# Forgetting-attention phase: reordered staging schedule (sample stage moved early, one bank-7 job per step) and shifted output turn-back across PE, ACT, DVE and Pool

A Trainium2 kernel in raw Bass, reviewed for correctness before it was run.

## The reference

~~~python
import math
import jax, jax.numpy as jnp
from jax import lax
import numpy as np
D_MODEL = 1024
BATCH = 1
SEQ = 1024
DEPTH = 1
DEC_BATCH = 1
DEC_SEQ = 64
PAST_LEN = 2048
CHUNK = 64
HEAD_DIM = 64
SWA_HEADS = 8
SWA_KV_HEADS = 2
SWA_GROUP = SWA_HEADS // SWA_KV_HEADS
WINDOW = 128
WIN_CHUNKS = WINDOW // CHUNK
BAND = (WIN_CHUNKS + 1) * CHUNK
FOX_HEADS = 8
FOX_BLOCK = 128
N_BUCKETS = 32
MAX_DISTANCE = 128
D_FF = -(-8 * D_MODEL // (3 * 256)) * 256
EPS = 1e-6
NEG = -1e30
SCALE = HEAD_DIM ** -0.5
FORGET_BIAS = 3.0
QA_W = SWA_HEADS * HEAD_DIM
KVA_W = SWA_KV_HEADS * HEAD_DIM
FOX_W = FOX_HEADS * HEAD_DIM
F_OFF = QA_W + 2 * KVA_W + 3 * FOX_W
N_IN = F_OFF + FOX_HEADS + 2 * D_MODEL
kernel_name = 'hybrid_swa_sink_fox_stream_step'
def rmsnorm(x, g):
    xf = x.astype(jnp.float32)
    xf = xf * lax.rsqrt(jnp.mean(xf * xf, axis=-1, keepdims=True) + EPS)
    return (xf * g.astype(jnp.float32)).astype(x.dtype)
def t5_bucket(rel):
    half = N_BUCKETS // 2
    max_exact = half // 2
    ret = jnp.where(rel > 0, half, 0)
    n = jnp.abs(rel)
    nf = jnp.maximum(n, 1).astype(jnp.float32)
    large = max_exact + (jnp.log(nf / max_exact) / math.log(MAX_DISTANCE / max_exact)
                         * (half - max_exact)).astype(jnp.int32)
    large = jnp.minimum(large, half - 1)
    return ret + jnp.where(n < max_exact, n, large)
def t5_bias(rel_table, rel):
    b = rel_table[t5_bucket(rel)].astype(jnp.float32)
    b = b.reshape(rel.shape[0], rel.shape[1], SWA_KV_HEADS, SWA_GROUP)
    return jnp.transpose(b, (2, 3, 0, 1))
def in_proj(h, w_in, b_in):
    B, T, _ = h.shape
    z = jnp.einsum('btd,dn->btn', h, w_in) + b_in
    splits = [QA_W, QA_W + KVA_W, QA_W + 2 * KVA_W, QA_W + 2 * KVA_W + FOX_W,
              QA_W + 2 * KVA_W + 2 * FOX_W, F_OFF, F_OFF + FOX_HEADS, F_OFF + FOX_HEADS + D_MODEL]
    qa, ka, va, qb, kb, vb, fl, ga, gb = jnp.split(z, splits, axis=-1)
    qa = qa.reshape(B, T, SWA_KV_HEADS, SWA_GROUP, HEAD_DIM)
    ka = ka.reshape(B, T, SWA_KV_HEADS, HEAD_DIM)
    va = va.reshape(B, T, SWA_KV_HEADS, HEAD_DIM)
    qb = qb.reshape(B, T, FOX_HEADS, HEAD_DIM)
    kb = kb.reshape(B, T, FOX_HEADS, HEAD_DIM)
    vb = vb.reshape(B, T, FOX_HEADS, HEAD_DIM)
    lf = jax.nn.log_sigmoid(fl.astype(jnp.float32))
    return qa, ka, va, qb, kb, vb, lf, ga, gb
def sink_attention(q, k, v, bias, mask, sink):
    s = jnp.einsum('nqkgd,nskd->nkgqs', q, k).astype(jnp.float32) * SCALE + bias
    s = jnp.where(mask, s, NEG)
    sk = sink.astype(jnp.float32).reshape(SWA_KV_HEADS, SWA_GROUP)[None, :, :, None, None]
    m = jnp.maximum(jnp.max(s, axis=-1, keepdims=True), sk)
    p = jnp.exp(s - m)
    p = p / (jnp.sum(p, axis=-1, keepdims=True) + jnp.exp(sk - m))
    return jnp.einsum('nkgqs,nskd->nqkgd', p.astype(v.dtype), v)
def fox_attend(q, k, v, cq, ck, q_pos, k_pos):
    s = jnp.einsum('bqhd,bshd->bhqs', q, k).astype(jnp.float32) * SCALE
    s = s + jnp.transpose(cq, (0, 2, 1))[..., :, None] - jnp.transpose(ck, (0, 2, 1))[..., None, :]
    s = jnp.where(k_pos[None, :] <= q_pos[:, None], s, NEG)
    p = jax.nn.softmax(s, axis=-1)
    return jnp.einsum('bhqs,bshd->bqhd', p.astype(v.dtype), v)
def merge_and_ffn(x, ya, yb, ga, gb, w_oa, w_ob, w_out, g_ffn, w_gu, w_down):
    ya_d = jnp.einsum('bte,ed->btd', ya, w_oa)
    yb_d = jnp.einsum('bte,ed->btd', yb, w_ob)
    merged = jax.nn.sigmoid(ga) * ya_d + jax.nn.sigmoid(gb) * yb_d
    x = x + jnp.einsum('btd,de->bte', merged, w_out)
    h = rmsnorm(x, g_ffn)
    a, u = jnp.split(jnp.einsum('btd,df->btf', h, w_gu), 2, axis=-1)
    return x + jnp.einsum('btf,fd->btd', jax.nn.silu(a) * u, w_down)
def layer_prompt(x, g_mix, w_in, b_in, rel_table, sink, w_oa, w_ob, w_out, g_ffn, w_gu, w_down):
    B, T, _ = x.shape
    nC = T // CHUNK
    h = rmsnorm(x, g_mix)
    qa, ka, va, qb, kb, vb, lf, ga, gb = in_proj(h, w_in, b_in)
    q = qa.reshape(B * nC, CHUNK, SWA_KV_HEADS, SWA_GROUP, HEAD_DIM)
    pad = ((0, 0), (WIN_CHUNKS * CHUNK, 0), (0, 0), (0, 0))
    kp = jnp.pad(ka, pad).reshape(B, nC + WIN_CHUNKS, CHUNK, SWA_KV_HEADS, HEAD_DIM)
    vp = jnp.pad(va, pad).reshape(B, nC + WIN_CHUNKS, CHUNK, SWA_KV_HEADS, HEAD_DIM)
    kband = jnp.concatenate([kp[:, i:i + nC] for i in range(WIN_CHUNKS + 1)], axis=2)
    vband = jnp.concatenate([vp[:, i:i + nC] for i in range(WIN_CHUNKS + 1)], axis=2)
    kband = kband.reshape(B * nC, BAND, SWA_KV_HEADS, HEAD_DIM)
    vband = vband.reshape(B * nC, BAND, SWA_KV_HEADS, HEAD_DIM)
    j = jnp.arange(BAND, dtype=jnp.int32)
    i = jnp.arange(CHUNK, dtype=jnp.int32)
    bias = t5_bias(rel_table, (j[None, :] - WIN_CHUNKS * CHUNK) - i[:, None])
    kvalid = (jnp.arange(nC, dtype=jnp.int32)[:, None] * CHUNK + j[None, :] - WIN_CHUNKS * CHUNK) >= 0
    mask = jnp.broadcast_to(kvalid[None], (B, nC, BAND)).reshape(B * nC, 1, 1, 1, BAND)
    ya = sink_attention(q, kband, vband, bias, mask, sink).reshape(B, T, QA_W)
    c = jnp.cumsum(lf, axis=1)
    k_pos = jnp.arange(T, dtype=jnp.int32)
    def fox_block(bi):
        start = bi * FOX_BLOCK
        qs = lax.dynamic_slice_in_dim(qb, start, FOX_BLOCK, axis=1)
        cq = lax.dynamic_slice_in_dim(c, start, FOX_BLOCK, axis=1)
        q_pos = start + jnp.arange(FOX_BLOCK, dtype=jnp.int32)
        return fox_attend(qs, kb, vb, cq, c, q_pos, k_pos)
    yb = lax.map(fox_block, jnp.arange(T // FOX_BLOCK, dtype=jnp.int32))
    yb = jnp.transpose(yb, (1, 0, 2, 3, 4)).reshape(B, T, FOX_W)
    x = merge_and_ffn(x, ya, yb, ga, gb, w_oa, w_ob, w_out, g_ffn, w_gu, w_down)
    state = (ka[:, T - WINDOW:], va[:, T - WINDOW:], kb, vb, lf.astype(x.dtype))
    return x, state
def layer_sample(x, ck_a, cv_a, ck_b, cv_b, clf_b, g_mix, w_in, b_in, rel_table, sink,
                 w_oa, w_ob, w_out, g_ffn, w_gu, w_down):
    Bd, Tn, _ = x.shape
    h = rmsnorm(x, g_mix)
    qa, ka, va, qb, kb, vb, lf, ga, gb = in_proj(h, w_in, b_in)
    q_pos = PAST_LEN + jnp.arange(Tn, dtype=jnp.int32)
    ka_all = jnp.concatenate([ck_a, ka], axis=1)
    va_all = jnp.concatenate([cv_a, va], axis=1)
    ka_pos = jnp.concatenate([PAST_LEN - WINDOW + jnp.arange(WINDOW, dtype=jnp.int32), q_pos])
    bias = t5_bias(rel_table, ka_pos[None, :] - q_pos[:, None])
    qc = q_pos // CHUNK
    kc = ka_pos // CHUNK
    mask = ((kc[None, :] <= qc[:, None]) & (kc[None, :] >= qc[:, None] - WIN_CHUNKS))[None, None, None]
    ya = sink_attention(qa, ka_all, va_all, bias, mask, sink).reshape(Bd, Tn, QA_W)
    kb_all = jnp.concatenate([ck_b, kb], axis=1)
    vb_all = jnp.concatenate([cv_b, vb], axis=1)
    c = jnp.cumsum(jnp.concatenate([clf_b.astype(jnp.float32), lf], axis=1), axis=1)
    kb_pos = jnp.arange(PAST_LEN + Tn, dtype=jnp.int32)
    yb = fox_attend(qb, kb_all, vb_all, c[:, PAST_LEN:], c, q_pos, kb_pos).reshape(Bd, Tn, FOX_W)
    x = merge_and_ffn(x, ya, yb, ga, gb, w_oa, w_ob, w_out, g_ffn, w_gu, w_down)
    state = (ka_all[:, Tn:], va_all[:, Tn:], kb, vb, lf.astype(x.dtype))
    return x, state
def setup_inputs(seed: int = 0) -> dict:
    key = jax.random.key(seed)
    ks = jax.random.split(key, 20)
    f32 = jnp.float32
    def nrm(k, shape, scale):
        return jax.random.normal(k, shape, f32) * scale
    x_prompt = nrm(ks[0], (BATCH, SEQ, D_MODEL), 1.0)
    x_sample = nrm(ks[1], (DEC_BATCH, DEC_SEQ, D_MODEL), 1.0)
    cache_swa_k = nrm(ks[2], (DEPTH, DEC_BATCH, WINDOW, SWA_KV_HEADS, HEAD_DIM), 1.0)
    cache_swa_v = nrm(ks[3], (DEPTH, DEC_BATCH, WINDOW, SWA_KV_HEADS, HEAD_DIM), 1.0)
    cache_fox_k = nrm(ks[4], (DEPTH, DEC_BATCH, PAST_LEN, FOX_HEADS, HEAD_DIM), 1.0)
    cache_fox_v = nrm(ks[5], (DEPTH, DEC_BATCH, PAST_LEN, FOX_HEADS, HEAD_DIM), 1.0)
    cache_fox_logf = jax.nn.log_sigmoid(FORGET_BIAS + nrm(ks[6], (DEPTH, DEC_BATCH, PAST_LEN, FOX_HEADS), 0.3))
    g_mix = 1.0 + nrm(ks[7], (DEPTH, D_MODEL), 0.02)
    w_in = nrm(ks[8], (DEPTH, D_MODEL, N_IN), D_MODEL ** -0.5)
    w_in = w_in.at[:, :, F_OFF:F_OFF + FOX_HEADS].multiply(0.1)
    b_in = nrm(ks[9], (DEPTH, N_IN), 0.02).at[:, F_OFF:F_OFF + FOX_HEADS].add(FORGET_BIAS)
    rel_bias = nrm(ks[10], (N_BUCKETS, SWA_HEADS), 0.1)
    sinks = nrm(ks[11], (DEPTH, SWA_HEADS), 0.5)
    w_oa = nrm(ks[12], (DEPTH, QA_W, D_MODEL), QA_W ** -0.5)
    w_ob = nrm(ks[13], (DEPTH, FOX_W, D_MODEL), FOX_W ** -0.5)
    w_out = nrm(ks[14], (DEPTH, D_MODEL, D_MODEL), D_MODEL ** -0.5)
    g_ffn = 1.0 + nrm(ks[15], (DEPTH, D_MODEL), 0.02)
    w_gu = nrm(ks[16], (DEPTH, D_MODEL, 2 * D_FF), D_MODEL ** -0.5)
    w_down = nrm(ks[17], (DEPTH, D_FF, D_MODEL), D_FF ** -0.5)
    g_final = 1.0 + nrm(ks[18], (D_MODEL,), 0.02)
    return {'x_prompt': x_prompt, 'x_sample': x_sample,
            'cache_swa_k': cache_swa_k, 'cache_swa_v': cache_swa_v,
            'cache_fox_k': cache_fox_k, 'cache_fox_v': cache_fox_v, 'cache_fox_logf': cache_fox_logf,
            'g_mix': g_mix, 'w_in': w_in, 'b_in': b_in, 'rel_bias': rel_bias, 'sinks': sinks,
            'w_oa': w_oa, 'w_ob': w_ob, 'w_out': w_out, 'g_ffn': g_ffn, 'w_gu': w_gu,
            'w_down': w_down, 'g_final': g_final}
def reference(x_prompt, x_sample, cache_swa_k, cache_swa_v, cache_fox_k, cache_fox_v, cache_fox_logf,
              g_mix, w_in, b_in, rel_bias, sinks, w_oa, w_ob, w_out, g_ffn, w_gu, w_down, g_final):
    xp = x_prompt
    xs = x_sample
    p_ak, p_av, p_bk, p_bv, p_lf = [], [], [], [], []
    s_ak, s_av, s_bk, s_bv, s_lf = [], [], [], [], []
    for l in range(DEPTH):
        xp, (ak, av, bk, bv, lf) = layer_prompt(
            xp, g_mix[l], w_in[l], b_in[l], rel_bias, sinks[l],
            w_oa[l], w_ob[l], w_out[l], g_ffn[l], w_gu[l], w_down[l])
        p_ak.append(ak); p_av.append(av); p_bk.append(bk); p_bv.append(bv); p_lf.append(lf)
        xs, (ak, av, bk, bv, lf) = layer_sample(
            xs, cache_swa_k[l], cache_swa_v[l], cache_fox_k[l], cache_fox_v[l], cache_fox_logf[l],
            g_mix[l], w_in[l], b_in[l], rel_bias, sinks[l],
            w_oa[l], w_ob[l], w_out[l], g_ffn[l], w_gu[l], w_down[l])
        s_ak.append(ak); s_av.append(av); s_bk.append(bk); s_bv.append(bv); s_lf.append(lf)
    y_prompt = rmsnorm(xp, g_final)
    y_sample = rmsnorm(xs, g_final)
    return (y_prompt, y_sample,
            jnp.stack(p_ak), jnp.stack(p_av), jnp.stack(p_bk), jnp.stack(p_bv), jnp.stack(p_lf),
            jnp.stack(s_ak), jnp.stack(s_av), jnp.stack(s_bk), jnp.stack(s_bv), jnp.stack(s_lf))
_drawn_inputs = setup_inputs
def setup_inputs(seed=0):
    import zlib
    import numpy as np
    out = dict(_drawn_inputs(seed))
    spreads = {}
    factors = {'cache_fox_logf': 64.0,
     'g_mix': 2.847,
     'rel_bias': 8.0,
     'sinks': 64.0,
     'g_ffn': 3.899,
     'g_final': 8.402}
    for name, (base, spread) in spreads.items():
        noise = np.random.default_rng([zlib.crc32(name.encode()), seed]).standard_normal(out[name].shape)
        drawn = base * np.exp(spread * noise) if base else spread * noise
        out[name] = __import__('jax').numpy.asarray(drawn.astype(out[name].dtype))
    for name, factor in factors.items():
        out[name] = (out[name] * factor).astype(out[name].dtype)
    return out
~~~

## The kernel before

This version passed the check below.

Parts that the change does not touch are left out, as marked.

~~~python
from contextlib import ExitStack
import concourse.bass as bass
from concourse import mybir
F32 = mybir.dt.float32
F32R = mybir.dt.float32r
ALU = mybir.AluOpType
ACT = mybir.ActivationFunctionType
AX_X = mybir.AxisListType.X
P = 128
D = 1024
KD = D // P
SEQ, DEC, PAST = 1024, 64, 2048
T = SEQ + DEC
NPT = SEQ // P
NT = NPT + 1
HD = 64
CHUNK, WINDOW = 64, 128
FF = 2816
NFF = FF // P
EPS = 1e-6
NEG = -1e30
LOWEST = -3e38
SCALE = HD ** -0.5
N_BUCKETS, MAX_DISTANCE = 32, 128
QA, KA, VA, QB, KB, VB = 0, 4, 5, 6, 10, 14
NZ = 18
F_OFF = NZ * P
GATE_A = F_OFF + 8
GATE_B = GATE_A + D
N_IN = GATE_B + D
SP = (PAST + DEC) // 2
THIRDS = [(0, 384), (384, 768), (768, T)]
GROUPS = [(0, 4, 0, 512, [(0, 512)]), (4, 5, 512, 576, [(0, 288), (288, 576)])]
NG = 576
REL = 384
CH_B = 0
CH_G = [NZ, NZ + 98]
OFF_C, OFF_D, OFF_E, OFF_F, PER_GROUP = 0, 24, 32, 76, 98
def rows_of(t):
    return P if t < NPT else DEC
class Attention:
    def __init__(self, units, tail):
        self.units, self.tail = units, tail
        pieces = groups = 0
# ... lines 45 to 62 left out
def build_program(nc, x_prompt, x_sample, cache_swa_k, cache_swa_v, cache_fox_k, cache_fox_v, cache_fox_logf,
# ... lines 64 to 91 left out
    h_save = nc.dram_tensor("h_save", [2, P, KD, T], F32, kind="Internal").ap()
    negc_d = nc.dram_tensor("negc_d", [8, T + PAST], F32, kind="Internal").ap()
    relrow_d = nc.dram_tensor("relrow_d", [8, REL], F32, kind="Internal").ap()
    with ExitStack() as ctx:
        base = (nc.sbuf_base + 63) // 64 * 64
        cursor = [base]
        def place(name, shape, dt=F32, at=None):
            n = 4
            for s in shape[1:]:
# ... lines 101 to 131 left out
        ROW = T * 4
# ... lines 133 to 201 left out
        ps = ctx.enter_context(nc.psum_tensor("ps", [P, 8, 512], F32))
        sems = {}
        def sem(name):
            if name not in sems:
                sems[name] = ctx.enter_context(nc.semaphore(name))
# ... lines 207 to 212 left out
        N_SMALL = 11
# ... lines 214 to 218 left out
        for g in range(2):
            for t in range(NT):
                for e in range(2):
                    R = rows_of(t)
# ... lines 223 to 237 left out
        for t in range(NPT):
            for e in range(2):
                W = P * (t + 1)
# ... lines 241 to 247 left out
                products.append((rows, P * t, P, ident_r[:, :], causal_r[:, :], False, True))
                fox_units.append(dict(rows=P, v=[vb_tok[:, j, 64 * e:64 * e + 64] for j in range(t + 1)], e=e, t=t, g=0,
                                      both=False, per_bank=4, first=LOWEST,
                                      pieces=[dict(w=W, add=negc_p[:, e, 0:W], products=products)]))
        pieces = []
        for c, w in ((0, 1024), (1024, 512), (1536, 512), (PAST, DEC)):
            products = []
            for b in range(0, w, 512):
                for e in range(2):
                    keys = ks_stack[:, e, c + b:c + b + min(512, w)]
                    rows = slice(0, P)
                    products.append((rows, b, min(512, w), qs_hi[:, e, :], keys, e == 0, False))
                    products.append((rows, b, min(512, w), qs_lo[:, e, :], keys, False, e == 1 and c < PAST))
            if c == PAST:
                products.append((slice(0, P), 0, DEC, ident_r[:, :], causal_s[:, :], False, True))
            pieces.append(dict(w=w, add=negc_s[:, c:c + w], products=products))
        fox_units.append(dict(rows=P, v=[vc[:, j, :] for j in range(PAST // P)] + [vk_tok[:, 0, :]], e=0, t=NPT, g=0,
                              both=True, per_bank=3, first=LOWEST, pieces=pieces))
        SWA, FOX = Attention(swa_units, False), Attention(fox_units, True)
        N_EARLY = 3
        stage = [("q", 0, 0, 4), ("q", 1, 0, 5), ("tok", vb_tok, 0, 6), ("q", 0, 1, 7), ("q", 1, 1, 7),
                 ("tok", vb_tok, 1, 7), ("tok", kb_tok, 0, 7), ("tok", kb_tok, 1, 7), ("sample", 0, 0, 7)]
        stage += [("cache", n, 0, 7) for n in range(4)]
        N_STAGE = len(stage)
        STAGE_SAMPLE = [g[0] for g in stage].index("sample")
        def highs(n):
            return sum(g[0] != "tok" for g in stage[:n])
        def pieces_before(it, plan, u):
            return it * plan.n_pieces + u["piece1"]
        def score_room(u):
            if u["both"]:
                return sprob[:, :, :].rearrange("p b c -> p (b c)")
            return sprob[0:u["rows"], u["n"] % 2, :]
        def turned_at(u):
            return 0 if u["both"] else (u["n"] % 2) * T
        def empty_groups(eng, copy, who, plan, tag, it, u):
            n, R, nb = u["n"], u["rows"], u["blocks"]
            mine = [g for g in range(u["group0"], u["group1"]) if plan.emptied(g)[0] == who]
            if mine and n >= 2:
                eng.wait_ge(sem(f"{tag}_o_ready"), it * plan.n_units + (n if u["both"] else n - 1))
            for g in mine:
                b0 = (g - u["group0"]) * u["per_bank"]
                b1 = min(b0 + u["per_bank"], nb)
                eng.wait_ge(sem(f"{tag}_pt_ready"), it * plan.n_groups + g + 1)
                last_rows = u["v"][nb - 1].shape[0]
                full = b1 if b1 < nb or last_rows == P else b1 - 1
                c0 = turned_at(u)
                if full > b0:
# ... lines 296 to 302 left out
        def _(sp):
# ... lines 304 to 349 left out
            def load_pair(it, first):
# ... lines 351 to 354 left out
                else:
                    sp.wait_ge(sem("x_stage_pe"), (it - 1) * N_STAGE + N_STAGE)
                    hold()
                sp.dma_start(kc_raw[:, :, :], ck_fox[:, :, bass.ds(P * it, P)]).then_inc(sem("x_kc_landed"), 16)
                if not first:
                    sp.wait_ge(sem("x_part_done"), (it - 1) * FOX.n_pieces + fox_units[2 * NPT]["piece0"])
                    hold()
                for e in range(2):
                    sp.dma_start(negc_p[:, e, :], negc_d[bass.ds(2 * it + e, 1), 0:SEQ].broadcast_to([P, SEQ])) \
                        .then_inc(sem("x_negp_landed"), 16)
                if not first:
                    sp.wait_ge(sem("x_part_done"), (it - 1) * FOX.n_pieces + FOX.n_pieces)
                    hold()
                for e in range(2):
# ... lines 369 to 371 left out
                if not first:
                    sp.wait_ge(sem("x_o_ready"), (it - 1) * FOX.n_units + FOX.n_units)
                    hold()
                sp.dma_start(vc[:, :, :], cv_fox[:, :, bass.ds(P * it, P)]).then_inc(sem("x_vc_landed"), 16)
# ... lines 376 to 378 left out
            for g, (t0, nt, tok0, ntok, _) in enumerate(GROUPS):
                b = CH_G[g]
                if g == 0:
                    sp.wait_ge(sem("x_ot_evac"), 4 * FOX.n_tiles)
                    sp.wait_ge(sem("kv_stored"), 16 * (8 + 4 * 4))
                    sp.dma_start(gffn_row[:, :], g_ffn.broadcast_to([P, D])).then_inc(sem("grow_landed"), 16)
# ... lines 385 to 424 left out
        def _(pool):
            nc.gpsimd.memset(ident[:, :], 0.0).then_inc(sem("pool_fill"), 1)
            nc.gpsimd.memset(anti[:, :], 0.0).then_inc(sem("pool_fill"), 1)
            nc.gpsimd.memset(causal[:, :], 0.0).then_inc(sem("pool_fill"), 1)
            pool.wait_ge(sem("pool_fill"), 3)
            nc.gpsimd.affine_select(out=ident[:, :], in_=ident[:, :], compare_op=ALU.not_equal, fill=1.0, base=0,
# ... lines 431 to 462 left out
            pool.dma_start(va_tok[:, NPT, :], cv_swa).then_inc(sem("swa_cache_landed"), 16)
            pool.wait_ge(sem("s_prep_evac"), 3)
            pool.dma_start(pk_swa, ka_out[:, 0, :]).then_inc(sem("kv_stored"), 16)
            pool.dma_start(sk_swa[WINDOW - DEC:WINDOW, :], ka_out[0:DEC, 1, :]).then_inc(sem("kv_stored"), 16)
            pool.dma_start(pv_swa, va_tok[:, NPT - 1, :]).then_inc(sem("kv_stored"), 16)
            pool.dma_start(sv_swa[WINDOW - DEC:WINDOW, :], va_tok[0:DEC, NPT + 1, :]).then_inc(sem("kv_stored"), 16)
            pool.wait_ge(sem("kv_stored"), 16 * 8)
            pool.wait_ge(sem("s_ot_evac"), 2 * SWA.n_tiles)
            with pool.Fori(0, 4) as it:
                for c in range(2):
                    nc.gpsimd.tensor_copy(cur[:, c, :], zT[:, bass.ds(VB + it, 1), 512 * c:512 * c + 512]) \
                        .then_inc(sem("x_cur"), 1)
                nc.gpsimd.tensor_copy(cur_s[:, 0, :], zT[:, bass.ds(VB + it, 1), SEQ:T]).then_inc(sem("x_cur"), 1)
                nc.gpsimd.tensor_copy(cur_s[:, 1, :], zT[:, bass.ds(KB + it, 1), SEQ:T]).then_inc(sem("x_cur"), 1)
                for c, n in ((0, 2), (1, 5)):
                    pool.wait_ge(sem("x_stage_pe"), it * N_STAGE + n + 1)
                    nc.gpsimd.tensor_copy(cur[:, c, :], zT[:, bass.ds(KB + it, 1), 512 * c:512 * c + 512]) \
                        .then_inc(sem("x_cur"), 1)
                pool.wait_ge(sem("x_lo"), it * N_STAGE + STAGE_SAMPLE + 1)
                pool.dma_start(pk_fox[:, :, bass.ds(P * it, P)], kb_tok[:, :, :]).then_inc(sem("kv_stored"), 16)
                pool.dma_start(sk_fox[:, bass.ds(P * it, P)], vk_tok[:, 1, :]).then_inc(sem("kv_stored"), 16)
                pool.dma_start(pv_fox[:, :, bass.ds(P * it, P)], vb_tok[:, :, :]).then_inc(sem("kv_stored"), 16)
                pool.dma_start(sv_fox[:, bass.ds(P * it, P)], vk_tok[:, 0, :]).then_inc(sem("kv_stored"), 16)
            for g, (t0, nt, _, _, _) in enumerate(GROUPS):
                for t in range(nt):
                    pool.wait_ge(sem(f"y_ready{g}"), t + 1)
                    dst = yp[t0 + t] if t0 + t < NPT else ys
                    pool.dma_start(dst, yn[0:rows_of(t0 + t), t % 2, :]).then_inc(sem(f"y_stored{g}{t % 2}"), 16)
        @block.scalar
        def _(a):
            def split_hi(n, slot):
                m = (n - slot) // 2 if isinstance(n, int) else None
                a.wait_ge(w_landed[slot], 32 * (m + 1) if m is not None else 16 * (n - slot) + 32)
                if not isinstance(n, int) or n >= 2:
                    a.wait_ge(w_used, n - 1)
                nc.scalar.copy(w_hi[:, slot, :], w_raw[:, slot, :]).then_inc(w_hi_done, 1)
            def norm_square(x_ap, junk, R, tag, t):
                nc.scalar.activation(junk, x_ap, ACT.Square, accum_out=stat[0:R, t % 8, 0:1]) \
# ... lines 501 to 510 left out
            def square_a(t):
                R = rows_of(t)
# ... lines 513 to 524 left out
            a.wait_ge(small_landed, 16 * 8)
            nc.scalar.copy(wf_hi[:, :, :], wf_raw[:, :, :]).then_inc(sem("wf_split"), 1)
            a.wait_ge(sem("lf_step"), 4)
            nc.scalar.activation(expo[:, :], negabs[:, :], ACT.Exp).then_inc(sem("lf_exp"), 1)
# ... lines 529 to 547 left out
            def attention(plan, tag, it, sink, between=None):
                U = plan.units
# ... lines 550 to 554 left out
                                             bias=negm[0:R, n % 4:n % 4 + 1])
                    probs = score_room(u)[:, 0:W]
                    nc.scalar.activation(probs, probs, ACT.Exp,
                                         bias=negm[0:R, n % 4:n % 4 + 1], accum_out=rowsum[0:R, n % 4:n % 4 + 1]) \
                        .then_inc(sem(f"{tag}_p_ready"), 1)
                exp(U[0])
                for u in U[:plan.n_steps]:
                    if u["n"] + 1 < plan.n_steps:
                        exp(U[u["n"] + 1])
                    empty_groups(a, nc.scalar.copy, "act", plan, tag, it, u)
                    if between:
                        between(u["n"])
                if plan.tail:
                    exp(U[-1])
                    empty_groups(a, nc.scalar.copy, "act", plan, tag, it, U[-1])
            a.wait_ge(sem("h_saved"), 32)
            with a.Fori(0, 2) as it:
                for g in range(2):
                    nc.scalar.mul(qa_cur[:, g, :], zT[:, bass.ds(2 * it + g, 1), :], SCALE).then_inc(sem("s_q_staged"), 1)
                attention(SWA, "s", it, True)
            a.wait_ge(sem("s_ot_evac"), 2 * SWA.n_tiles)
            nc.scalar.copy(ident_r[:, :], ident[:, :]).then_inc(sem("x_consts_act"), 1)
            nc.scalar.copy(causal_r[:, :], causal[:, :]).then_inc(sem("x_consts_act"), 1)
            for e in range(2):
                rows = slice(64 * e, 64 * e + 64)
                nc.scalar.copy(causal_s[rows, :], causal[rows, rows]).then_inc(sem("x_consts_act"), 1)
            for q in (qs_hi, qs_lo):
                for e in range(2):
                    nc.scalar.mul(q[:, e, :], ident[:, :], 0.0).then_inc(sem("x_consts_act"), 1)
            def stage_hi(it, n):
                kind, x, c, bank = stage[n]
                if kind == "tok":
                    return
                a.wait_ge(sem("x_stage_pe"), it * N_STAGE + n + 1)
                if kind == "q":
                    ins = nc.scalar.mul(q_hi[:, x, 512 * c:512 * c + 512], ps[:, bank, :], SCALE)
                elif kind == "cache":
                    for e in range(2):
                        rows = slice(64 * e, 64 * e + 64)
                        ins = nc.scalar.copy(ks_stack[rows, e, 512 * x:512 * x + 512], ps[rows, bank, :])
                else:
                    for e in range(2):
                        nc.scalar.mul(qs_hi[:, e, DEC * e:DEC * e + DEC], ps[:, bank, DEC * e:DEC * e + DEC], SCALE)
                        rows = slice(64 * e, 64 * e + 64)
                        ins = nc.scalar.copy(ks_stack[rows, e, PAST:PAST + DEC], zT[rows, bass.ds(KB + it, 1), SEQ:T])
                ins.then_inc(sem("x_hi"), 1)
            with a.Fori(0, 4) as it:
                for e in range(2):
                    rows = slice(64 * e, 64 * e + 64)
                    nc.scalar.copy(k_stack[rows, e, :], zT[rows, bass.ds(KB + it, 1), 0:SEQ]).then_inc(sem("x_k_hi"), 1)
                for n in range(N_EARLY):
                    stage_hi(it, n)
                attention(FOX, "x", it, False,
                          lambda step: stage_hi(it, N_EARLY + step) if N_EARLY + step < N_STAGE else None)
            for g, (t0, nt, tok0, ntok, slices) in enumerate(GROUPS):
                b = CH_G[g]
                a.wait_ge(sem("x_ot_evac"), 4 * FOX.n_tiles)
                a.wait_ge(sem("kv_stored"), 16 * (8 + 4 * 4))
                if g == 1:
                    a.wait_ge(sem("f0_evac"), 2 * GROUPS[0][1])
                for k in range(KD):
                    blk = QA + k if k < 4 else QB + k - 4
                    nc.scalar.copy(ab_hi[:, k, 0:ntok], zT[:, blk, tok0:tok0 + ntok]).then_inc(sem(f"ab_hi{g}"), 1)
                def gate(j, which, out):
                    n = (18 if which == 0 else 26) + j
                    bcol = bin_cols[:, bass.ds(n, 1)] if not isinstance(n, int) else bin_cols[:, n:n + 1]
                    for s, (c0, c1) in enumerate(slices):
                        nc.scalar.activation(out[:, c0:c1], ps[:, 2 * (2 * which) + s, 0:c1 - c0], ACT.Sigmoid, bias=bcol) \
                            .then_inc(sem(f"gate{g}"), 1)
                def merged_hi(j):
                    a.wait_ge(sem(f"c{g}_sum"), j + 1)
                    dst = mg_hi[:, bass.ds(j, 1), 0:ntok] if not isinstance(j, int) else mg_hi[:, j, 0:ntok]
                    nc.scalar.copy(dst, tmp_b[:, 0:ntok]).then_inc(sem(f"c{g}_hi"), 1)
                def c_block(j, n, slot, first):
                    split_hi(n + 1, (slot + 1) % 2)
# ... lines 630 to 648 left out
                def square_d(t):
                    R = rows_of(t0 + t)
# ... lines 651 to 663 left out
                def e_block(f, n, par, first):
                    split_hi(n + 1, 1)
                    split_hi(n + 2, 0)
                    if not first:
                        a.wait_ge(sem(f"e{g}_act"), len(slices) * (f - 1))
                    for s, (c0, c1) in enumerate(slices):
                        nc.scalar.activation(silu[:, par, c0:c1], ps[:, 4 * par + s, 0:c1 - c0], ACT.Silu) \
# ... lines 671 to 676 left out
                def act_hi(m, kt, par, first):
                    if not first:
                        a.wait_ge(w_used, b + OFF_F + m - 1)
                    src = act[:, bass.ds(kt, 2), 0:ntok] if not isinstance(kt, int) else act[:, kt:kt + 2, 0:ntok]
                    nc.scalar.copy(as_hi[:, par, :, 0:ntok], src).then_inc(sem(f"f{g}_ahi"), 1)
                a.wait_ge(sem(f"e{g}_act"), len(slices) * NFF)
                act_hi(0, 0, 0, True)
                for half in range(2):
# ... lines 685 to 695 left out
                def square_y(t):
                    R = rows_of(t0 + t)
# ... lines 698 to 707 left out
        def _(v):
# ... lines 709 to 733 left out
            for t in range(NT):
                R = rows_of(t)
# ... lines 736 to 756 left out
            nc.vector.scalar_tensor_tensor(out=negabs[:, :], in0=logit[:, :], scalar=-1.0, in1=logit[:, :],
                                           op0=ALU.mult, op1=ALU.min).then_inc(sem("lf_step"), 2)
            v.wait_ge(sem("lf_exp"), 1)
            nc.vector.tensor_scalar(onep[:, :], expo[:, :], 1.0, None, ALU.add).then_inc(sem("lf_step"), 1)
            v.wait_ge(sem("lf_step"), 5)
            nc.vector.scalar_tensor_tensor(out=expo[:, :], in0=onep[:, :], scalar=1.0, in1=expo[:, :],
# ... lines 763 to 767 left out
            nc.vector.scalar_tensor_tensor(out=lf[:, :], in0=logit[:, :], scalar=0.0, in1=logp[:, :],
                                           op0=ALU.min, op1=ALU.subtract).then_inc(sem("lf_ready"), 1)
            split_lo(1, 1)
            split_lo(2, 0)
# ... lines 772 to 826 left out
            def attention(plan, tag, it, sink, dst_block, between=None):
                U = plan.units
# ... lines 829 to 852 left out
                def normalise(u):
# ... lines 854 to 860 left out
                    if u["both"]:
                        for h in range(2):
                            rows = slice(64 * h, 64 * h + 64)
                            ins = nc.vector.tensor_scalar(o_tok[rows, tl, 0:HD], ps[rows, 6, HD * h:HD * h + HD], rinv[rows, c],
                                                          None, ALU.mult)
                    else:
                        ins = nc.vector.tensor_scalar(o_tok[0:R, tl, 64 * e:64 * e + 64], ps[0:R, 6, 0:HD], rinv[0:R, c], None,
                                                      ALU.mult)
                    ins.then_inc(sem(f"{tag}_o_evac"), 1)
                def turn_back(u):
                    R = u["rows"]
                    v.wait_ge(sem(f"{tag}_ot_ready"), it * plan.n_tiles + u["tile"] + 1)
                    block = bass.ds(dst_block(it, u["g"]), 1)
                    if u["both"]:
                        for h in range(2):
                            rows = slice(64 * h, 64 * h + 64)
                            ins = nc.vector.tensor_copy(zT[rows, block, SEQ:T], ps[0:64, 7, 64 * h:64 * h + 64])
                    else:
                        ins = nc.vector.tensor_copy(zT[:, block, P * u["t"]:P * u["t"] + R], ps[:, 7, 0:R])
                    ins.then_inc(sem(f"{tag}_ot_evac"), 1)
                scores(U[0])
                scores(U[1])
                for n in range(plan.n_steps):
                    empty_groups(v, nc.vector.tensor_copy, "dve", plan, tag, it, U[n])
                    if n >= 2 and U[n - 2]["last_head"]:
                        turn_back(U[n - 2])
                    if n + 2 < plan.n_steps:
                        scores(U[n + 2])
                    elif plan.tail and n + 1 == plan.n_steps:
                        v.wait_ge(sem("x_negs_landed"), 32 * it + 32)
                        scores(U[-1])
                    if between:
                        between(n)
                    if n >= 1:
                        normalise(U[n - 1])
                u = U[plan.n_steps - 1]
                normalise(u)
                turn_back(u)
                if plan.tail:
                    empty_groups(v, nc.vector.tensor_copy, "dve", plan, tag, it, U[-1])
                    normalise(U[-1])
                    turn_back(U[-1])
            with v.Fori(0, 2) as it:
                nc.vector.tensor_copy(ka_cur[:, :], ka_dup[:, bass.ds(it, 1), :]).then_inc(sem("s_staged"), 1)
                nc.vector.tensor_copy(va_cur[:, 0:NT, :], va_tok[:, 0:NT, bass.ds(HD * it, HD)]).then_inc(sem("s_staged"), 1)
                nc.vector.tensor_copy(va_cur[0:DEC, NT, :], va_tok[0:DEC, NT, bass.ds(HD * it, HD)]).then_inc(sem("s_staged"), 1)
# ... lines 907 to 909 left out
                v.wait_ge(small_landed, 16 * 8)
                attention(SWA, "s", it, True, lambda i, g: 2 * i + g)
            v.wait_ge(sem("kv_stored"), 16 * 8)
            for e in range(2):
# ... lines 914 to 916 left out
            def scaled_rest(out, x, hi):
                return nc.vector.scalar_tensor_tensor(out=out, in0=x, scalar=SCALE, in1=hi.bitcast(F32), op0=ALU.mult,
                                                      op1=ALU.subtract)
            def stack_lo(stack, src, e, c0, c1, src_cols):
                hi, lo = slice(64 * e, 64 * e + 64), slice(64 - 64 * e, 128 - 64 * e)
                return nc.vector.tensor_tensor(stack[lo, e, c0:c1], src(hi, src_cols), stack[hi, e, c0:c1].bitcast(F32),
                                               ALU.subtract)
            def stage_lo(it, n):
                kind, x, c, bank = stage[n]
                if kind == "tok":
                    v.wait_ge(sem("x_stage_pe"), it * N_STAGE + n + 1)
                    ins = nc.vector.tensor_copy(x[:, 4 * c:4 * c + 4, :], ps[:, bank, :].rearrange("p (t c) -> p t c", t=4))
                else:
                    v.wait_ge(sem("x_hi"), it * highs(N_STAGE) + highs(n + 1))
                    if kind == "q":
                        ins = scaled_rest(q_lo[:, x, 512 * c:512 * c + 512], ps[:, bank, :], q_hi[:, x, 512 * c:512 * c + 512])
# ... lines 933 to 935 left out
                    else:
# ... lines 937 to 940 left out
                        for e in range(2):
                            ins = stack_lo(ks_stack, lambda r, cc: zT[r, bass.ds(KB + it, 1), cc], e, PAST, PAST + DEC,
                                           slice(SEQ, T))
                ins.then_inc(sem("x_lo"), 1)
            v.wait_ge(sem("x_consts_act"), 8)
            with v.Fori(0, 4) as it:
                for e in range(2):
                    v.wait_ge(sem("x_k_hi"), 2 * it + e + 1)
                    stack_lo(k_stack, lambda r, cc: zT[r, bass.ds(KB + it, 1), cc], e, 0, SEQ, slice(0, SEQ)) \
                        .then_inc(sem("x_k_lo"), 1)
                v.wait_ge(sem("kv_stored"), 16 * 8 + 64 * it)
                for n in range(N_EARLY):
                    stage_lo(it, n)
                v.wait_ge(sem("x_negp_landed"), 32 * it + 32)
                attention(FOX, "x", it, False, lambda i, g: QB + i,
                          lambda step: stage_lo(it, N_EARLY + step) if N_EARLY + step < N_STAGE else None)
            for g, (t0, nt, tok0, ntok, slices) in enumerate(GROUPS):
                b = CH_G[g]
                ns = len(slices)
                for k in range(KD):
                    blk = QA + k if k < 4 else QB + k - 4
                    v.wait_ge(sem(f"ab_hi{g}"), k + 1)
                    nc.vector.tensor_tensor(ab_lo[:, k, 0:ntok], zT[:, blk, tok0:tok0 + ntok], ab_hi[:, k, 0:ntok].bitcast(F32),
                                            ALU.subtract).then_inc(sem(f"ab_lo{g}"), 1)
                def times_gate(out, sig, which):
                    for s, (c0, c1) in enumerate(slices):
                        nc.vector.tensor_tensor(out[:, c0:c1], ps[:, 2 * (2 * which + 1) + s, 0:c1 - c0], sig[:, c0:c1], ALU.mult) \
                            .then_inc(sem(f"c{g}_gated"), 1)
# ... lines 969 to 993 left out
                def residual(half, done, name):
                    v.wait_ge(w_used, done)
                    for t in range(nt):
                        R = rows_of(t0 + t)
# ... lines 998 to 1011 left out
                for t in range(nt):
                    R = rows_of(t0 + t)
# ... lines 1014 to 1057 left out
                for t in range(nt):
                    R = rows_of(t0 + t)
# ... lines 1060 to 1063 left out
        def _(pe):
            def split_product(out, l_hi, l_lo, r_hi, r_lo, start, stop):
                nc.tensor.matmul(out, l_hi, r_hi, start=start, stop=False)
                nc.tensor.matmul(out, l_hi, r_lo, start=False, stop=False)
                return nc.tensor.matmul(out, l_lo, r_hi, start=False, stop=stop)
            def t_block(slot, kts, bank0, slices, x_hi, x_lo, ready=None):
                hi, lo = v8(w_hi, slot), v8(w_lo, slot)
                for s, (c0, c1) in enumerate(slices):
# ... lines 1072 to 1095 left out
            for t in range(NT):
                R = rows_of(t)
# ... lines 1098 to 1114 left out
            for n, tiles in enumerate(groups):
                if n >= 2:
                    pe.wait_ge(sem("turn_lf_dve"), n - 1)
                for j, src in enumerate(tiles):
                    R = src.shape[0]
# ... lines 1120 to 1139 left out
            nc.tensor.transpose(ps[0:DEC, 6, P:2 * P], zT[:, KA, SEQ:T], ident[:, :])
            nc.tensor.transpose(ps[:, 6, 2 * P:3 * P], zT[:, KA, SEQ - P:SEQ], ident[:, :]).then_inc(sem("s_prep_pe"), 1)
            pe.wait_ge(sem("swa_cache_landed"), 32)
            nc.tensor.transpose(ps[:, 7, 0:P], ck_sb[:, :], ident[:, :]).then_inc(sem("s_prep_pe"), 1)
            def hold():
                pe.sem_inc(sem("pe_hold"), 1)
            def attention(plan, tag, it, between=None):
                U = plan.units
# ... lines 1148 to 1157 left out
                def turn(u):
                    n, R, nb = u["n"], u["rows"], u["blocks"]
                    pe.wait_ge(sem(f"{tag}_p_ready"), it * plan.n_units + n + 1)
                    for g in range(u["group0"], u["group1"]):
# ... lines 1162 to 1166 left out
                        for blk in range(b0, min(b0 + u["per_bank"], nb)):
                            K = u["v"][blk].shape[0]
# ... lines 1169 to 1171 left out
                def outputs(u):
# ... lines 1173 to 1182 left out
                    for blk, val in enumerate(u["v"]):
                        K = val.shape[0]
# ... lines 1185 to 1187 left out
                    last.then_inc(sem(f"{tag}_o_ready"), 1)
                def turn_outputs(u, staged=0):
                    R, tl = u["rows"], u["tile"]
                    pe.wait_ge(sem(f"{tag}_o_evac"), it * plan.n_units + u["n"] + 1)
                    if tl >= 1:
                        pe.wait_ge(sem(f"{tag}_ot_evac"), it * plan.n_tiles + tl)
                    if staged:
                        pe.wait_ge(sem("x_lo"), it * N_STAGE + staged)
                    hold()
                    w = HD if u["both"] else 2 * HD
                    nc.tensor.transpose(ps[0:w, 7, 0:R], o_tok[0:R, tl % 2, 0:w], ident[0:R, 0:R]) \
                        .then_inc(sem(f"{tag}_ot_ready"), 1)
                scores(U[0])
                scores(U[1])
                for n in range(plan.n_steps):
                    turn(U[n])
                    if n >= 2 and U[n - 2]["last_head"]:
                        turn_outputs(U[n - 2], min(N_EARLY + n, N_STAGE) if between else 0)
                    if n + 2 < plan.n_steps:
                        scores(U[n + 2])
                    elif plan.tail and n + 1 == plan.n_steps:
                        pe.wait_ge(sem("x_lo"), it * N_STAGE + N_STAGE)
                        hold()
                        scores(U[-1])
                    if between:
                        between(n)
                    if n >= 1:
                        outputs(U[n - 1])
                u = U[plan.n_steps - 1]
                outputs(u)
                turn_outputs(u)
                if plan.tail:
                    turn(U[-1])
                    outputs(U[-1])
                    turn_outputs(U[-1])
            with pe.Fori(0, 2) as it:
                pe.wait_ge(sem("s_staged"), 5 * it + 5)
                pe.wait_ge(sem("s_q_staged"), 2 * it + 2)
                attention(SWA, "s", it)
            pe.wait_ge(sem("x_consts_act"), 8)
            pe.wait_ge(sem("x_consts_dve"), 2)
            def stage_pe(it, n):
                kind, x, c, bank = stage[n]
                tiles = (n - N_EARLY - 1) // 2
                if tiles >= 1:
                    pe.wait_ge(sem("x_ot_evac"), it * FOX.n_tiles + tiles)
                if n > N_EARLY:
                    pe.wait_ge(sem("x_lo"), it * N_STAGE + n)
                elif n == N_EARLY:
                    pe.wait_ge(sem("x_lo"), it * N_STAGE + N_EARLY)
                if kind == "tok":
                    pe.wait_ge(sem("x_cur"), it * 6 + (1 + c if x is vb_tok else 5 + c))
                elif kind == "sample":
                    pe.wait_ge(sem("x_cur"), it * 6 + 4)
                elif kind == "cache":
                    pe.wait_ge(sem("x_kc_landed"), 16 * it + 16)
                hold()
                if kind == "q":
                    last = nc.tensor.matmul(ps[:, bank, :], sel[:, x, :], zT[:, bass.ds(QB + it, 1), 512 * c:512 * c + 512],
                                            start=True, stop=True)
                elif kind == "tok":
                    for j in range(4):
                        last = nc.tensor.transpose(ps[:, bank, P * j:P * j + P], cur[:, c, P * j:P * j + P], ident[:, :])
                elif kind == "cache":
                    for j in range(4):
                        last = nc.tensor.transpose(ps[:, bank, P * j:P * j + P], kc_raw[:, 4 * x + j, :], ident[:, :])
                else:
                    for e in range(2):
                        nc.tensor.matmul(ps[:, bank, DEC * e:DEC * e + DEC], sel[:, e, :], zT[:, bass.ds(QB + it, 1), SEQ:T],
                                         start=True, stop=True)
                    for j in range(2):
                        last = nc.tensor.transpose(ps[0:DEC, bank, P + P * j:2 * P + P * j], cur_s[:, j, :], ident[:, :])
                last.then_inc(sem("x_stage_pe"), 1)
            with pe.Fori(0, 4) as it:
                for n in range(N_EARLY):
                    stage_pe(it, n)
                pe.wait_ge(sem("x_k_lo"), 2 * it + 2)
                pe.wait_ge(sem("x_lo"), it * N_STAGE + 2)
                hold()
                def between(step):
                    if N_EARLY + step < N_STAGE:
                        stage_pe(it, N_EARLY + step)
                attention(FOX, "x", it, between)
            pe.wait_ge(sem("x_ot_evac"), 4 * FOX.n_tiles)
            for g, (t0, nt, tok0, ntok, slices) in enumerate(GROUPS):
                b = CH_G[g]
                ns = len(slices)
                if g == 1:
                    pe.wait_ge(sem("f0_evac"), 2 * GROUPS[0][1])
                pe.wait_ge(sem(f"hg_landed{g}"), 64)
                def c_block(j, n, slot, first):
                    s1 = (slot + 1) % 2
                    pe.wait_ge(w_lo_done, n + 1)
                    if not first:
                        pe.wait_ge(sem(f"gate{g}"), 2 * ns * (j - 1) + ns)
                    t_block(slot, range(KD), 0, slices, hg_hi, hg_lo).then_inc(w_used, 1)
                    pe.wait_ge(w_lo_done, n + 2)
                    if not first:
                        pe.wait_ge(sem(f"gate{g}"), 2 * ns * j)
                    t_block(s1, range(KD), 4, slices, hg_hi, hg_lo).then_inc(w_used, 1)
# ... lines 1288 to 1299 left out
                def token_products(slot, half, first, last_k, l_hi, l_lo, k_of):
                    hi, lo = v2(w_hi, slot), v2(w_lo, slot)
                    for q in range(2):
                        for t in range(nt):
                            R = rows_of(t0 + t)
# ... lines 1305 to 1349 left out
_INS = ['x_prompt', 'x_sample', 'cache_swa_k', 'cache_swa_v', 'cache_fox_k', 'cache_fox_v', 'cache_fox_logf',
        'g_mix', 'w_in', 'b_in', 'rel_bias', 'sinks', 'w_oa', 'w_ob', 'w_out', 'g_ffn', 'w_gu', 'w_down', 'g_final']
_OUTS = [(1, 1024, 1024), (1, 64, 1024), (1, 1, 128, 2, 64), (1, 1, 128, 2, 64), (1, 1, 1024, 8, 64), (1, 1, 1024, 8, 64),
# ... lines 1353 to 1360 left out
def kernel(**inputs):
# ... lines 1362 to 1367 left out
    for name in _INS:
        a = _np.ascontiguousarray(inputs[name])
        arrays[f"in_{name}_dram"] = a
        args.append(nc.dram_tensor(f"in_{name}_dram", a.shape, _mybir.dt.from_np(a.dtype), kind="ExternalInput").ap())
    arrays["in_onehot_dram"] = bucket_onehot()
    args.append(nc.dram_tensor("in_onehot_dram", (N_BUCKETS, REL), _mybir.dt.float32, kind="ExternalInput").ap())
    for i, shape in enumerate(_OUTS):
        args.append(nc.dram_tensor(f"out_{i}_dram", shape, _mybir.dt.float32, kind="ExternalOutput").ap())
# ... lines 1376 to 1379 left out
~~~

## The change

The change spreads the staging of a head pair's queries, keys and values more evenly over the attention steps. Four stages, now including the sample stage, run before the first scores; the other nine go only to steps in which PE does not also transpose an output tile, so bank 7 has one job per step. ACT and DVE evacuate a stage one step after PE produced it, and DVE copies a transposed output tile back one step later than before. PE, ACT and DVE should then wait less on one another.

~~~diff
--- before.py
+++ after.py
@@ -263,14 +263,19 @@
             pieces.append(dict(w=w, add=negc_s[:, c:c + w], products=products))
         fox_units.append(dict(rows=P, v=[vc[:, j, :] for j in range(PAST // P)] + [vk_tok[:, 0, :]], e=0, t=NPT, g=0,
                               both=True, per_bank=3, first=LOWEST, pieces=pieces))
         SWA, FOX = Attention(swa_units, False), Attention(fox_units, True)
-        N_EARLY = 3
-        stage = [("q", 0, 0, 4), ("q", 1, 0, 5), ("tok", vb_tok, 0, 6), ("q", 0, 1, 7), ("q", 1, 1, 7),
-                 ("tok", vb_tok, 1, 7), ("tok", kb_tok, 0, 7), ("tok", kb_tok, 1, 7), ("sample", 0, 0, 7)]
+        N_EARLY = 4
+        stage = [("q", 0, 0, 4), ("q", 1, 0, 5), ("tok", vb_tok, 0, 6), ("sample", 0, 0, 7), ("q", 0, 1, 7), ("q", 1, 1, 7),
+                 ("tok", vb_tok, 1, 7), ("tok", kb_tok, 0, 7), ("tok", kb_tok, 1, 7)]
+        N_TOKEN_LAYOUT = len(stage)
         stage += [("cache", n, 0, 7) for n in range(4)]
         N_STAGE = len(stage)
-        STAGE_SAMPLE = [g[0] for g in stage].index("sample")
+        free_steps = [n for n in range(FOX.n_steps) if n < 2 or not fox_units[n - 2]["last_head"]]
+        stage_of_step = {n: N_EARLY + k for k, n in enumerate(free_steps) if N_EARLY + k < N_STAGE}
+        assert len(stage_of_step) == N_STAGE - N_EARLY
+        def staged_by(n):
+            return N_EARLY + sum(k < n for k in stage_of_step)
         def highs(n):
             return sum(g[0] != "tok" for g in stage[:n])
         def pieces_before(it, plan, u):
             return it * plan.n_pieces + u["piece1"]
@@ -468,18 +473,17 @@
             pool.dma_start(sv_swa[WINDOW - DEC:WINDOW, :], va_tok[0:DEC, NPT + 1, :]).then_inc(sem("kv_stored"), 16)
             pool.wait_ge(sem("kv_stored"), 16 * 8)
             pool.wait_ge(sem("s_ot_evac"), 2 * SWA.n_tiles)
             with pool.Fori(0, 4) as it:
-                for c in range(2):
-                    nc.gpsimd.tensor_copy(cur[:, c, :], zT[:, bass.ds(VB + it, 1), 512 * c:512 * c + 512]) \
-                        .then_inc(sem("x_cur"), 1)
+                nc.gpsimd.tensor_copy(cur[:, 0, :], zT[:, bass.ds(VB + it, 1), 0:512]).then_inc(sem("x_cur"), 1)
                 nc.gpsimd.tensor_copy(cur_s[:, 0, :], zT[:, bass.ds(VB + it, 1), SEQ:T]).then_inc(sem("x_cur"), 1)
                 nc.gpsimd.tensor_copy(cur_s[:, 1, :], zT[:, bass.ds(KB + it, 1), SEQ:T]).then_inc(sem("x_cur"), 1)
-                for c, n in ((0, 2), (1, 5)):
+                nc.gpsimd.tensor_copy(cur[:, 1, :], zT[:, bass.ds(VB + it, 1), 512:1024]).then_inc(sem("x_cur"), 1)
+                for c, n in ((0, 2), (1, 6)):
                     pool.wait_ge(sem("x_stage_pe"), it * N_STAGE + n + 1)
                     nc.gpsimd.tensor_copy(cur[:, c, :], zT[:, bass.ds(KB + it, 1), 512 * c:512 * c + 512]) \
                         .then_inc(sem("x_cur"), 1)
-                pool.wait_ge(sem("x_lo"), it * N_STAGE + STAGE_SAMPLE + 1)
+                pool.wait_ge(sem("x_lo"), it * N_STAGE + N_TOKEN_LAYOUT)
                 pool.dma_start(pk_fox[:, :, bass.ds(P * it, P)], kb_tok[:, :, :]).then_inc(sem("kv_stored"), 16)
                 pool.dma_start(sk_fox[:, bass.ds(P * it, P)], vk_tok[:, 1, :]).then_inc(sem("kv_stored"), 16)
                 pool.dma_start(pv_fox[:, :, bass.ds(P * it, P)], vb_tok[:, :, :]).then_inc(sem("kv_stored"), 16)
                 pool.dma_start(sv_fox[:, bass.ds(P * it, P)], vk_tok[:, 0, :]).then_inc(sem("kv_stored"), 16)
@@ -560,11 +564,11 @@
                 exp(U[0])
                 for u in U[:plan.n_steps]:
                     if u["n"] + 1 < plan.n_steps:
                         exp(U[u["n"] + 1])
-                    empty_groups(a, nc.scalar.copy, "act", plan, tag, it, u)
                     if between:
                         between(u["n"])
+                    empty_groups(a, nc.scalar.copy, "act", plan, tag, it, u)
                 if plan.tail:
                     exp(U[-1])
                     empty_groups(a, nc.scalar.copy, "act", plan, tag, it, U[-1])
             a.wait_ge(sem("h_saved"), 32)
@@ -604,9 +608,9 @@
                     nc.scalar.copy(k_stack[rows, e, :], zT[rows, bass.ds(KB + it, 1), 0:SEQ]).then_inc(sem("x_k_hi"), 1)
                 for n in range(N_EARLY):
                     stage_hi(it, n)
                 attention(FOX, "x", it, False,
-                          lambda step: stage_hi(it, N_EARLY + step) if N_EARLY + step < N_STAGE else None)
+                          lambda step: stage_hi(it, stage_of_step[step - 1]) if step - 1 in stage_of_step else None)
             for g, (t0, nt, tok0, ntok, slices) in enumerate(GROUPS):
                 b = CH_G[g]
                 a.wait_ge(sem("x_ot_evac"), 4 * FOX.n_tiles)
                 a.wait_ge(sem("kv_stored"), 16 * (8 + 4 * 4))
@@ -881,20 +885,21 @@
                 scores(U[0])
                 scores(U[1])
                 for n in range(plan.n_steps):
                     empty_groups(v, nc.vector.tensor_copy, "dve", plan, tag, it, U[n])
-                    if n >= 2 and U[n - 2]["last_head"]:
-                        turn_back(U[n - 2])
                     if n + 2 < plan.n_steps:
                         scores(U[n + 2])
-                    elif plan.tail and n + 1 == plan.n_steps:
+                    if between:
+                        between(n)
+                    if plan.tail and n + 1 == plan.n_steps:
                         v.wait_ge(sem("x_negs_landed"), 32 * it + 32)
                         scores(U[-1])
-                    if between:
-                        between(n)
+                    if n >= 3 and U[n - 3]["last_head"]:
+                        turn_back(U[n - 3])
                     if n >= 1:
                         normalise(U[n - 1])
                 u = U[plan.n_steps - 1]
+                turn_back(U[plan.n_steps - 3])
                 normalise(u)
                 turn_back(u)
                 if plan.tail:
                     empty_groups(v, nc.vector.tensor_copy, "dve", plan, tag, it, U[-1])
@@ -952,9 +957,9 @@
                 for n in range(N_EARLY):
                     stage_lo(it, n)
                 v.wait_ge(sem("x_negp_landed"), 32 * it + 32)
                 attention(FOX, "x", it, False, lambda i, g: QB + i,
-                          lambda step: stage_lo(it, N_EARLY + step) if N_EARLY + step < N_STAGE else None)
+                          lambda step: stage_lo(it, stage_of_step[step - 1]) if step - 1 in stage_of_step else None)
             for g, (t0, nt, tok0, ntok, slices) in enumerate(GROUPS):
                 b = CH_G[g]
                 ns = len(slices)
                 for k in range(KD):
@@ -1200,20 +1205,20 @@
                 scores(U[0])
                 scores(U[1])
                 for n in range(plan.n_steps):
                     turn(U[n])
-                    if n >= 2 and U[n - 2]["last_head"]:
-                        turn_outputs(U[n - 2], min(N_EARLY + n, N_STAGE) if between else 0)
                     if n + 2 < plan.n_steps:
                         scores(U[n + 2])
                     elif plan.tail and n + 1 == plan.n_steps:
                         pe.wait_ge(sem("x_lo"), it * N_STAGE + N_STAGE)
                         hold()
                         scores(U[-1])
-                    if between:
-                        between(n)
                     if n >= 1:
                         outputs(U[n - 1])
+                    if n >= 2 and U[n - 2]["last_head"]:
+                        turn_outputs(U[n - 2], staged_by(n) if between else 0)
+                    elif between:
+                        between(n)
                 u = U[plan.n_steps - 1]
                 outputs(u)
                 turn_outputs(u)
                 if plan.tail:
@@ -1227,19 +1232,18 @@
             pe.wait_ge(sem("x_consts_act"), 8)
             pe.wait_ge(sem("x_consts_dve"), 2)
             def stage_pe(it, n):
                 kind, x, c, bank = stage[n]
-                tiles = (n - N_EARLY - 1) // 2
-                if tiles >= 1:
-                    pe.wait_ge(sem("x_ot_evac"), it * FOX.n_tiles + tiles)
-                if n > N_EARLY:
+                if n >= N_EARLY:
+                    step = free_steps[n - N_EARLY]
+                    tiles = (step - 1) // 2
+                    if tiles >= 1:
+                        pe.wait_ge(sem("x_ot_evac"), it * FOX.n_tiles + tiles)
                     pe.wait_ge(sem("x_lo"), it * N_STAGE + n)
-                elif n == N_EARLY:
-                    pe.wait_ge(sem("x_lo"), it * N_STAGE + N_EARLY)
                 if kind == "tok":
-                    pe.wait_ge(sem("x_cur"), it * 6 + (1 + c if x is vb_tok else 5 + c))
+                    pe.wait_ge(sem("x_cur"), it * 6 + (1 + 3 * c if x is vb_tok else 5 + c))
                 elif kind == "sample":
-                    pe.wait_ge(sem("x_cur"), it * 6 + 4)
+                    pe.wait_ge(sem("x_cur"), it * 6 + 3)
                 elif kind == "cache":
                     pe.wait_ge(sem("x_kc_landed"), 16 * it + 16)
                 hold()
                 if kind == "q":
@@ -1263,12 +1267,9 @@
                     stage_pe(it, n)
                 pe.wait_ge(sem("x_k_lo"), 2 * it + 2)
                 pe.wait_ge(sem("x_lo"), it * N_STAGE + 2)
                 hold()
-                def between(step):
-                    if N_EARLY + step < N_STAGE:
-                        stage_pe(it, N_EARLY + step)
-                attention(FOX, "x", it, between)
+                attention(FOX, "x", it, lambda step: stage_pe(it, stage_of_step[step]) if step in stage_of_step else None)
             pe.wait_ge(sem("x_ot_evac"), 4 * FOX.n_tiles)
             for g, (t0, nt, tok0, ntok, slices) in enumerate(GROUPS):
                 b = CH_G[g]
                 ns = len(slices)
~~~

## The check

The check is the build for the chip, then a run in the instruction-level simulator with its race detector on. The run must end, and the outputs must be finite and agree with the reference within bounds. The ways it can end:

A. it passes
B. a data race: two accesses to the same memory (SBUF, PSUM or DRAM) that nothing orders, a PSUM bank conflict among them
C. a semaphore race: a wait that different increments can meet, or an increment or clear that is not ordered with a wait and can change what the wait sees
D. deadlock or hang: instructions wait on each other for ever, whether the build finds the cycle, the simulator stops, or the run times out
E. NaN or inf turns up in an output or on the way
F. wrong values: finite, but they differ from the reference by more than the check allows
G. a read of memory that was never written or still holds another tile's data, or an access out of bounds
H. the build refuses the kernel: no space, an operand or instruction that the hardware rules do not allow, or a check of the builder such as low-precision accumulation
I. the chip stops the program with an error

## The review, before the run

**Schedule.** `free_steps` is 0,1,2,4,6,8,10,12,14. `stage_of_step` maps these to stages 4..12, so nine stages fill nine slots and the assertion holds. ACT and DVE use `step - 1`, so stage 12 is evacuated at step 15, which is inside the loop.

**Counts.**
- `x_cur` order is vb0, sample v, sample k, vb1, kb0, kb1. The waits 1, 4, 5+c and 3 match it.
- Pool overwrites `cur` after stages 2 and 6, which are the two vb stages. Its wait for `N_TOKEN_LAYOUT` = 9 covers every read of `cur` and `cur_s`, and every write of `kb_tok`, `vb_tok` and `vk_tok`.
- `highs` gives 9 per trip and 3 after the early stages, matching ACT.
- DVE waits `kv_stored` for `16 * 8 + 64 * it` before its early stages, so the earlier sample stage cannot overwrite `vk_tok` during its store.

**Turn-back.** DVE handles U[1]..U[11] at steps 4..14, then U[13] and U[15] after the loop. SWA with 36 steps works the same way. Reuse of `o_tok` is safe: tile k-2 is turned back at step 2k, and tile k is first written at step 2k+1.

**Deadlock.**
- PE step 4 waits for `x_ot_evac` 1, which DVE gives in its step 4 after work that needs only PE's earlier step-4 instructions.
- PE step 3 waits for `staged_by(3)` = 7. DVE supplies it in step 3 after `scores(U[5])`, which PE has already issued.
- At step 15, PE's wait for 13 needs ACT and DVE step 15, which need PE step 14 and `turn(U[15])`.
- ACT running `between` before `empty_groups` waits only on PE's previous step. No cycle found.

**Data readiness.** The second-half queries (stages 4 and 5) and `vb_tok` half 1 (stage 6) are covered by `x_lo` waits before U[8]. Bank 6 is free before `outputs(U[0])`, because `between(0)` waits for `x_lo` 4. Banks 4 and 5 keep the wait for 2.

**Bank 7 inside a trip.** Stage 4 waits for `x_lo` 4. Later stages wait for the turned tiles, and `turn_outputs` waits for `staged_by(n)`. These alternate correctly.

**Bank 7 across trips: least trusted.** A trip ends with PE's `turn_outputs(U[-1])` writing `ps[0:w, 7, 0:R]`. DVE's `turn_back(U[-1])` then reads `ps[0:64, 7, 64 * h:64 * h + 64]` and raises `x_ot_evac` to 9(it+1).

PE does not wait for that value. It starts the next trip with `stage_pe(it, 0..3)`, and stage 3 is now `("sample", 0, 0, 7)`. Since 3 < `N_EARLY`, the block `if n >= N_EARLY:` is skipped, and with it both the `x_ot_evac` and `x_lo` waits.

What remains before the write to `ps[:, bank, DEC * e:DEC * e + DEC]`:
- Stages 0 and 1 have no cross-engine wait.
- Stage 2 waits for `x_cur` 6it+1 and stage 3 for 6it+3. Pool gives these after seeing only `x_lo` (it-1)*13+9, a mid-trip DVE event that precedes the tail's turn-back.
- `hold()` increments PE's own semaphore and orders nothing with DVE.
- The `x_k_lo` and `x_lo` waits come after the early stages.

So for trips 1, 2 and 3, PE's write of columns 0..127 of bank 7 is unordered with DVE's read of the same columns and bank. On trip 0, `x_consts_act` follows `s_ot_evac`, so that one is ordered. Before the change, the first bank-7 stage was stage 3 with `N_EARLY` = 3. It waited for `x_lo` it*13+3, which put it behind DVE's previous trip. The other early banks are safe: bank 6 through `x_o_evac`, and banks 4 and 5 presumably through the evacuation waits in `outputs`, whose lines are left out.

DVE's two short copies probably finish before PE gets through three stages, so the values could well be right. The Trainium skill's PSUM page treats a PE write with a VectorE read on one bank and quadrant as a collision, and a detector that follows semaphores will see no edge here.

**Numerics.** The arithmetic is unchanged.

Chances: A 13, B 77, C 2, D 4, E 1, F 1, G 1, H 1, I 0.
Forecast: B

## The result

The version failed with a data race.

~~~text
PsumBankConflict: PSUM bank conflict (core 0): PE WRITE(ps) and the earlier DVE READ(ps) both use PSUM bank 7, partitions 0-31, and nothing orders them: the earlier instruction is DVE instruction #771 and engine PE is only synchronized with DVE instructions through #769. Two engines may not access one 2048-byte PSUM bank within the same 32-partition quadrant at the same time, reads included and whether or not their bytes overlap (here partitions 0-63 on DVE and 0-127 on PE): the bank is one single-ported RAM per partition and the hardware does not arbitrate. On trn2 the NEFF runs to completion and NRT reports TRAINIUM_NC_ERROR_TYPE_PSUM_COLLISION (NRT_EXEC_COMPLETED_WITH_ERR, code 1004), a colliding read can return corrupted data and a colliding Activation or DVE write is mostly dropped; measured for every pairing of a PE write, an Activation read or write and a DVE read or write in one block, clean across quadrants and across banks. Order the two with a semaphore wait, or put them on different banks. (neuron-cc's scheduler fences such pairs, in a pass concourse does not run; Tile serializes the accesses to each PSUM bank.)
Prior Instruction I-4384 : DVE TensorCopy out=[dt.float32@zT_74_set:R[DVE_tmp_4389][[19584, 64], [1, 64]]] in=[dt.float32@ps_set+3648:[[4096, 64], [1, 64]]]  update:S[x_ot_evac]++1
Current Instruction I-6634 :  PE Matmult out=[dt.float32@ps_set+3584:[[4096, 128], [1, 64]]] in=[dt.float32@zT_74_set:R[PE_tmp_6632][[19584, 128], [1, 64]], dt.float32@sel_116_set:[[256, 128], [1, 128]]] start_tensor_calc=True stop_tensor_calc=True tile_size=(128, 128) tile_position=(0, 0) 
~~~

## The repair

A later version passed the same check. Against the failing version:

~~~diff
--- before.py
+++ after.py
@@ -1233,18 +1233,20 @@
             pe.wait_ge(sem("x_consts_dve"), 2)
             def stage_pe(it, n):
                 kind, x, c, bank = stage[n]
                 if n >= N_EARLY:
                     step = free_steps[n - N_EARLY]
                     tiles = (step - 1) // 2
                     if tiles >= 1:
                         pe.wait_ge(sem("x_ot_evac"), it * FOX.n_tiles + tiles)
                     pe.wait_ge(sem("x_lo"), it * N_STAGE + n)
+                elif bank == 7:
+                    pe.wait_ge(sem("x_lo"), it * N_STAGE + 1)
                 if kind == "tok":
                     pe.wait_ge(sem("x_cur"), it * 6 + (1 + 3 * c if x is vb_tok else 5 + c))
                 elif kind == "sample":
                     pe.wait_ge(sem("x_cur"), it * 6 + 3)
                 elif kind == "cache":
                     pe.wait_ge(sem("x_kc_landed"), 16 * it + 16)
                 hold()
                 if kind == "q":
                     last = nc.tensor.matmul(ps[:, bank, :], sel[:, x, :], zT[:, bass.ds(QB + it, 1), 512 * c:512 * c + 512],
~~~

## Why

**The fault.** Two code places share PSUM bank 7, one at the end of a loop trip and one near the start of the next.

At the end of a FOX trip, PE runs `turn_outputs(U[-1])`, which writes `ps[0:w, 7, 0:R]`. DVE then runs `turn_back(U[-1])`: two copies out of `ps[0:64, 7, 64 * h:64 * h + 64]`, the second of which raises `x_ot_evac`. PE's next wait on `x_ot_evac` comes in `stage_pe` at step 4 of the next trip or, after the last trip, in `pe.wait_ge(sem("x_ot_evac"), 4 * FOX.n_tiles)`.

PE goes straight on to the early stages of the next trip. The change set `N_EARLY = 4` and made stage 3 `("sample", 0, 0, 7)`. Both cross-engine waits that guard bank 7 sit under `if n >= N_EARLY:`, and 3 is less than 4. What is left:

- Stages 0 and 1 have no cross-engine wait.
- Stages 2 and 3 wait for `x_cur`. Pool raises it after seeing `x_lo` at (it-1)·13 + 9, an event in the middle of DVE's previous trip.
- `hold()` increments a semaphore of PE itself.

None of these follows DVE's last two copies. Trip 0 has no earlier FOX trip, so the pair exists from trip 1 on.

**Before the change.** With `N_EARLY = 3` the early stages used banks 4, 5 and 6 only. The first bank-7 stage was n = 3, and `elif n == N_EARLY:` made it wait for `x_lo` at it·13 + 3. That value comes from DVE's own new trip, after the old trip's copies.

**The message.** Bank 7 starts at element 7·512 = 3584.

- The DVE instruction reads from 3648, which is column 64, over 64 partitions and 64 columns, and updates `x_ot_evac`. That is the h = 1 copy of a `both` unit, which only the tail has.
- The PE matmul writes 128 partitions by 64 columns at 3584. Its inputs are `zT` and `sel`. That is the e = 0 matmul of the sample stage.

In each trip the sample stage comes before the tail, so the read belongs to an earlier trip. The columns of the reported pair, 0–63 and 64–127, do not even overlap; the same bank and quadrant is enough. PE was "only synchronized with DVE instructions through #769". This fits the `x_o_evac` increment in `normalise`, followed by two copies, #770 and #771. That numbering is a reading of the code; the tool names only #771.

**The repair.** `elif bank == 7:` with `pe.wait_ge(sem("x_lo"), it * N_STAGE + 1)` removes it. DVE reaches it·13 + 1 in `stage_lo(it, 0)`, which stands after the previous trip's `turn_back(U[-1])` in DVE's own stream. The edge is therefore real, and it cures the fault rather than silencing the check.

It cannot deadlock. `stage_lo(it, 0)` needs ACT's `stage_hi(it, 0)`, and that needs PE's stage 0, which PE has already issued. The other waits ahead of it on DVE are fed by ACT and by Pool's stores of the trip before.

Nothing else differs in the repair. The new `free_steps` schedule, the `x_cur` order, the later `turn_back` and the swapped order on ACT all stand in the version that passed, so they did not cause the failure.

**Not settled.** The message does not print the trip. No run shows whether the two accesses overlap in time or whether any output would have been wrong. Waiting for `x_ot_evac` at `it * FOX.n_tiles` in stage 3 should also work; not run.

## On a chip

It could do harm: the Trainium skill's PSUM page says a TensorE write and a VectorE read on one bank and quadrant at the same time raise `PSUM_COLLISION`, with status 1004 and mostly wrong data for the reader, and the tool message gives the same status and says that a colliding read can return corrupted data. Whether they meet depends on timing. PE has three stages to run before its write while DVE has two short copies, so the collision may be rare or absent, and nothing shown measures it.

## The review in hindsight

The review was right. The deciding step was to follow bank 7 over the back edge of the loop rather than only within a trip: "Since 3 < `N_EARLY`, the block `if n >= N_EARLY:` is skipped, and with it both the `x_ot_evac` and `x_lo` waits." It then listed every wait PE still had and showed that each rests on an event before DVE's tail copy. It also named the old wait at it·13 + 3 that had covered the pair.

One detail reads differently in the message. It described the clash as being on "the same columns and bank". The pair the tool reported has disjoint columns, 0–63 for PE and 64–127 for DVE. The h = 0 copy does share columns with the reported matmul, so the statement holds for the whole stage, but the rule needs only the bank and the quadrant, as the review's next paragraph says.

## What to carry to other kernels

When a stage moves across a threshold such as `N_EARLY` that decides which waits it gets, list the banks it touches and check that a wait still covers each one. In a loop, pair the first user of a PSUM bank in a trip with the last user on each other engine in the trip before, and find the semaphore that joins them; a wait on an event in the middle of the other engine's earlier trip does not cover that trip's tail. Count by bank and 32-partition quadrant, since disjoint columns do not make two engines safe.
